# A change to a kernel

A Trainium2 kernel in raw Bass. Each change is traced through the code before it is run; then its result is given, and at the end why.

## The inputs

From the reference program:

~~~python
D_MODEL = 1024
BATCH = 1
SEQ = 512
DEPTH = 1
DEC_BATCH = 8
DEC_SEQ = 1
PAST_LEN = 2048
PAGE_SIZE = 128
N_HEADS = 16
HEAD_DIM = 64
N_KV_HEADS = 4
GROUP = N_HEADS // N_KV_HEADS
WINDOW = 128
BLOCK = 128
ROPE_THETA = 500000.0
ROPE_DIM = HEAD_DIM // 4
Q_WIDTH = N_HEADS * HEAD_DIM
KV_WIDTH = N_KV_HEADS * HEAD_DIM
POOL_WINDOWS = (2, 4, 8, 16)
POOL_GROUPS = 4
POOL_WIDTH = D_MODEL // 2
POOL_GROUP_DIM = POOL_WIDTH // POOL_GROUPS
POOL_STATE = max(POOL_WINDOWS) - 1
N_MEM = 256
MEM_HEADS = 4
MEM_HEAD_DIM = 64
MEM_WIDTH = MEM_HEADS * MEM_HEAD_DIM
N_BRANCHES = 3
IN_SIZES = (Q_WIDTH, KV_WIDTH, KV_WIDTH, POOL_WIDTH, MEM_WIDTH, N_BRANCHES * D_MODEL)
IN_WIDTH = sum(IN_SIZES)
N_EXPERT_GROUPS = 4
EXPERTS_PER_GROUP = 4
N_EXPERTS = N_EXPERT_GROUPS * EXPERTS_PER_GROUP
TOP_K_INNER = 2
D_EXPERT = 512
ALPHA = (2.0 * DEPTH) ** 0.25
BETA = (8.0 * DEPTH) ** -0.25
LN_EPS = 1e-5
kernel_name = 'hybrid_swa_pool_memxattn_hmoe_step'
~~~

The reference program's inputs, by name, type and shape:

~~~text
x_prompt: float32 [1, 512, 1024]
x_sample: float32 [8, 1, 1024]
cache_win_k: float32 [1, 8, 128, 4, 64]
cache_win_v: float32 [1, 8, 128, 4, 64]
state_pool: float32 [1, 8, 15, 512]
cache_mem_k: float32 [1, 8, 256, 4, 64]
cache_mem_v: float32 [1, 8, 256, 4, 64]
mem_prompt: float32 [1, 256, 1024]
w_in: float32 [1, 1024, 5376]
sinks: float32 [1, 16]
w_pool_mix: float32 [1, 4, 128, 128]
pool_scale: float32 [1, 512]
w_mem_k: float32 [1, 1024, 256]
w_mem_v: float32 [1, 1024, 256]
w_branch_a: float32 [1, 1024, 1024]
w_branch_b: float32 [1, 512, 1024]
w_branch_c: float32 [1, 256, 1024]
w_out: float32 [1, 1024, 1024]
ln1_g: float32 [1, 1024]
ln1_b: float32 [1, 1024]
w_group: float32 [1, 1024, 4]
b_group: float32 [1, 4]
w_router: float32 [1, 1024, 4, 4]
b_router: float32 [1, 4, 4]
w_gate: float32 [1, 16, 1024, 512]
w_up: float32 [1, 16, 1024, 512]
w_down: float32 [1, 16, 512, 1024]
ln2_g: float32 [1, 1024]
ln2_b: float32 [1, 1024]
~~~

## The kernel

This version passes the check below. Parts that the changes do not touch are left out, as marked.

~~~python
from contextlib import ExitStack
import concourse.bass as bass
from concourse import mybir
F32 = mybir.dt.float32
F32R = mybir.dt.float32r
I32 = mybir.dt.int32
BF16 = mybir.dt.bfloat16
ALU = mybir.AluOpType
ACT = mybir.ActivationFunctionType
AX = mybir.AxisListType
P = 128
D = 1024
KD = D // P
# ... lines 14 to 16 left out
TT = 5
TR = T // TT
# ... lines 19 to 25 left out
NE = NG * EG
DE = 512
CAP = P
# ... lines 29 to 39 left out
C_ID, C_ROT, C_COS, C_SIN, C_MASK = 0, 128, 256, 776, 1296
C_POOL, C_UP, C_ONE, C_I4, C_I16, C_B1, C_TOK, C_BM, C_I8, C_END = (
    1552, 1616, 1720, 1848, 1852, 1868, 1884, 1889, 1897, 1905)
NCH = NE + NOVER
G_LT, G_BK, G_CH, G_ROW, G_END = 0, 256, 272, 272 + NCH + 1, 272 + NCH + 1 + CAP
Q_SINK, Q_SINKR, Q_PSC, Q_BIAS, Q_END = 0, 16, 17, 21, 41
def decoder_step(nc, a, o):
    ctx = ExitStack()
    with ctx:
        def sem(name):
            return ctx.enter_context(nc.semaphore(name))
        def at(name, offset, shape, dt=F32):
            return nc.alloc_sbuf_tensor_at(name, shape, dt, offset=offset)
        RING, X, Z, OAL = 16512, 74880, 109120, 142400
        OB, OC, ML, CON, PRM, VV, TAIL = 159040, 175680, 184000, 200640, 208320, 211200, 222464
        SL = MPW * 4
# ... lines 56 to 70 left out
        con = at("con", CON, [P, C_END])
# ... lines 72 to 91 left out
        stat = at("stat", TAIL + 512, [P, 2, 8, 4])
        nsink = at("nsink", TAIL + 768, [P, 17])
        kvrow = at("kvrow", TAIL + 1024, [P, 512])
# ... lines 95 to 100 left out
        srow = at("srow", TAIL + 3072, [P, 264])
        scol = at("scol", TAIL + 4160, [P, P + NS])
        pcol = at("pcol", TAIL + 4704, [P, P])
        pnew = at("pnew", TAIL + 5216, [P, P])
        sstat = at("sstat", TAIL + 5728, [P, 16])
        qsp = at("qsp", TAIL + 5792, [P, 2, 2, NS, GRP])
        cqp = at("cqp", TAIL + 6304, [P, 2, 2, NS])
        kns = at("kns", TAIL + 6432, [P, 2, NS])
        urow = at("urow", TAIL + 3072, [P, 512])
# ... lines 110 to 113 left out
        hall = at("hall", RING + 2 * SL, [TR, TT, D])
# ... lines 115 to 117 left out
        lnb = at("lnb", VV + 4096, [P, D])
        lstat = [at(f"lstat{s}", VV + 8192 + s * 128, [P, 32]) for s in range(2)]
        R0 = ML
        K0 = VV + 8448
        K1 = TAIL + 5120
        gb16 = at("gb16", TAIL, [2 * KD, P])
        wgb = at("wgb", K1, [P, 2, KD, 20])
        brow = at("brow", K1 + 1280, [P, 20])
        l1stat = [at(f"l1stat{t}", TAIL + t * 96, [P, 24]) for t in range(TT)]
# ... lines 127 to 133 stand in the diff
        rankc = at("rankc", K1 + 640, [TR, TT, NE])
        tokm = at("tokm", K1 + 1152, [TR, 2, TT])
        both = rt("both", 11, [TR, TT, NE], BF16)
        upperb, onesb = at("upperb", K0 + 1216, [TR, TR], BF16), at("onesb", K0 + 1440, [TR, TR], BF16)
        m1, m2, i1, i2 = (rt(n, 12 + k, [TR, TT]) for k, n in enumerate(("m1", "m2", "i1", "i2")))
        w12 = at("w12", K0, [TR, 2, TT])
        picked = at("picked", R0 + 18 * 320, [TR, 2, TT, NE])
# ... lines 141 to 147 stand in the diff
        chunkr = at("chunkr", R0 + 47 * 320, [TR, 2, TT, NE], F32R)
        chunkw = at("chunkw", R0 + 40 * 320, [TR, 2, TT, NE])
        rowhot = at("rowhot", TAIL, [TR, 2, TT, CAP], F32R)
        ove = at("ove", K0 + 128, [P, 16], I32)
        slots = at("slots", K0 + 192, [P, NCH], I32)
        dest = at("dest", K0 + 288, [P, NCH], I32)
        wslot = at("wslot", K0 + 384, [P, NCH])
        spare = at("spare", K0 + 480, [P, NCH])
# ... lines 156 to 163 left out
        bhot = at("bhot", B0, [TR, 2, TT, CAP], F32R)
# ... lines 165 to 175 left out
        xethi = at("xethi", E0 + 4096, [P, KD, P], F32R)
        xetlo = at("xetlo", E0 + 8192, [P, KD, P], F32R)
        xethi1 = at("xethi1", E0 + 22528, [P, KD, P], F32R)
        xetlo1 = at("xetlo1", TAIL, [P, KD, P], F32R)
# ... lines 180 to 184 left out
        yout = [at("yout0", E0 + 22528, [P, D]), at("yout1", TAIL, [P, D])]
# ... lines 186 to 188 left out
        pick = [at(f"pick{q}", CON + 4 * c, [P, TT, TR], F32R) for q, c in enumerate((C_COS, C_SIN))]
        hthi2 = at("hthi2", E0 + 4096, [P, 4, P], F32R)
        htlo2 = at("htlo2", E0 + 8192, [P, 4, P], F32R)
        iotar = at("iotar", TAIL + 6432, [P, TR])
        destf = at("destf", TAIL + 6848, [P, 2])
        fsum, fmean, fsq, fvar, froot, fadj, frstd, fshift = (
            at(f"fln{n}", TAIL + 4096 + 32 * n, [P, TT]) for n in range(8))
# ... lines 196 to 198 left out
        ps = ctx.enter_context(nc.psum_tensor("ps", [P, 8, 512], F32))
# ... lines 200 to 230 left out
        h_ps, h_sum, h_stat, h_root, h_fac, h_nrm, h_gain, h_done, h_last, h_sent = (sem(n) for n in (
            "h_ps", "h_sum", "h_stat", "h_root", "h_fac", "h_nrm", "h_gain", "h_done", "h_last", "h_sent"))
        ht_ps, ht_out, lg_ps, lg_out = sem("ht_ps"), sem("ht_out"), sem("lg_ps"), sem("lg_out")
        rc_in, rd, gd_ok, dist_ok, r_exp, both_ok, rank_ps, list_ok, over_ok = (sem(n) for n in (
            "rc_in", "rd", "gd_ok", "dist_ok", "r_exp", "both_ok", "rank_ps", "list_ok", "over_ok"))
        slot_ps, slot_ok, wslot_ok = sem("slot_ps"), sem("slot_ok"), sem("wslot_ok")
# ... lines 237 to 239 left out
        slc_ok, xet_ps, xet_hi, xet_lo = (sem(n) for n in ("slc_ok", "xet_ps", "xet_hi", "xet_lo"))
        xe_in, y_sent = [sem(f"xe_in{q}") for q in range(2)], sem("y_sent")
# ... lines 242 to 245 left out
        f_init, f_again, f_sum, f_sq, f_stat, f_root, f_fac, f_nrm, f_gain, f_done, f_last, f_sent = (sem(n) for n in (
            "f_init", "f_again", "f_sum", "f_sq", "f_stat", "f_root", "f_fac", "f_nrm", "f_gain", "f_done", "f_last",
# ... lines 248 to 273 left out
        def both_dims(src, n):
            return src.rearrange("p (a n) -> p a n", a=1).broadcast_to([TR, TT, n])
# ... lines 276 to 281 left out
        def _(sp):
# ... lines 283 to 287 left out
            def piece(n, src, width, first=False):
                if not first:
# ... lines 290 to 320 left out
            def half_cache(dst, src, q, arrived):
                for t in range(2):
                    sp.dma_start(dst[q][:, :, :].rearrange("p (b t) d -> p b t d", t=2)[:, :, t, :],
                                 src[:, 4 * q:4 * q + 4, t, :]).then_inc(arrived, 16)
# ... lines 325 to 356 left out
            sp.dma_start(lng[:, :], a["ln1_g"].broadcast_to([P, D])).then_inc(ln_in, 16)
            sp.dma_start(lnb[:, :], a["ln1_b"].broadcast_to([P, D])).then_inc(ln_in, 16)
# ... lines 359 to 365 left out
            def expert_piece(n, s, src, first=False):
                if not first:
                    sp.wait_ge(ehi_ok, n + 1 - ER)
                    sp.wait_ge(elo_ok, n + 1 - ER)
                sp.dma_start(eraw[s][:, :], src).then_inc(eraw_in[s], 16)
            wg = a["w_gate"].rearrange("e (p h k) n -> e h p (k n)", h=2, k=4)
            wu = a["w_up"].rearrange("e (p h k) n -> e h p (k n)", h=2, k=4)
            wd = a["w_down"].rearrange("e (p h k) n -> e h p (k n)", h=2, k=2)
            def of(w, e, h):
                return w[bass.ds(e, 1), h].rearrange("a p n -> (a p) n")
            for n in range(2):
                sp.wait_ge(hi_split, N_O + 3 + n)
                sp.wait_ge(lo_split, N_O + 3 + n)
                expert_piece(n, n, wg[0, n], True)
            sp.wait_ge(h_sum, TT + 1)
            sp.dma_start(rcon[:, :], a["route_consts"]).then_inc(rc_in, 16)
            expert_piece(2, 2, wu[0, 0], True)
            for n in range(2):
# ... lines 384 to 397 stand in the diff
                expert_piece(12 + n, n, wu[2, n])
            for n in range(2):
                expert_piece(14 + n, 2 + n, wd[1, n])
            def weights(e, odd):
                n = 6 * odd - 2
                for k, w in enumerate((wg, wg, wu, wu)):
                    expert_piece(6 * e - 2 + k, (n + k) % ER, of(w, e, k % 2))
                for k in range(2):
                    expert_piece(6 * e + 2 + k, (n + 4 + k) % ER, of(wd, e - 1, k))
# ... lines 407 to 410 left out
            for k in range(2):
                expert_piece(6 * NE - 2 + k, ER - 2 + k, wd[NE - 1, k])
            sp.wait_ge(xet_ps, NE)
# ... lines 414 to 416 left out
            def sums(t, arrived):
                sp.dma_start(res[t][:, :], f_dram[t * TR:t * TR + TR, :]).then_inc(arrived, 16)
            for t in range(TT):
                sums(t, eraw_in[t])
            sp.dma_start(lng[:, :], a["ln2_g"].broadcast_to([P, D])).then_inc(ln_in, 16)
            sp.dma_start(lnb[:, :], a["ln2_b"].broadcast_to([P, D])).then_inc(ln_in, 16)
            sp.wait_ge(over_ok, 1)
            n_over = sp.value_load(ove[0:1, 8:9], min_val=0, max_val=NOVER)
            with sp.If(n_over > 0):
                with sp.Fori(0, NOVER) as j:
                    e = sp.value_load(ove[0:1, bass.ts(j, 1)], min_val=0, max_val=NE - 1)
                    with sp.If(j < n_over):
                        for k, w in enumerate((wg, wg, wu, wu, wd, wd)):
# ... lines 430 to 444 left out
        def _(ac):
# ... lines 446 to 448 left out
            def split(n, s, width, arrived, first=False, out=None):
                ac.wait_ge(raw_in[s], arrived)
                if not first:
                    ac.wait_ge(piece_used, n - 1)
                ac.activation(whi[s][:, 0:width] if out is None else out, raw[s][:, 0:width], ACT.Copy)\
# ... lines 454 to 650 left out
            for t in range(TT):
# ... lines 652 to 658 left out
                ac.activation(hall[:, t, :], hall[:, t, :], ACT.Identity, bias=ls[:, 20:21], scale=ls[:, 18:19])\
                  .then_inc(h_nrm, 1)
            def esplit(n, s, arrived, first=False):
                ac.wait_ge(eraw_in[s], arrived)
                if not first:
                    ac.wait_ge(e_used, n - 2)
                ac.activation(ehi[s % 3][:, :], eraw[s][:, :], ACT.Copy).then_inc(ehi_ok, 1)
            def xet(c, hi=xethi):
                ac.wait_ge(xet_ps, c + 1)
                ac.activation(hi[:, :, :].rearrange("p (a k) c -> p a (k c)", a=2), ps[:, 4:6, :], ACT.Copy)\
                  .then_inc(xet_hi, 1)
# ... lines 670 to 675 left out
            def y_copy(c, q, ready, sent=None):
                ac.wait_ge(e_used, ready)
                if sent is not None:
# ... lines 679 to 688 left out
            def expert(i, odd, y=True, more=True):
                e = 2 * i + odd
                def piece(e, k):
                    esplit(6 * e + k, 6 * odd + k, 16 * i + 16)
                piece(e, 0)
                if y:
                    y_copy(e - 2, odd, 6 * e - 2, None if y == "first" else 16 * (e - 3))
# ... lines 696 to 700 left out
                if more:
                    xet(e + 1)
# ... lines 703 to 709 left out
            esplit(0, 0, 16, True)
            esplit(1, 1, 16, True)
            ac.wait_ge(gd_ok, 1)
            ac.activation(gd[:, :, :], gd[:, :, :], ACT.Exp).then_inc(r_exp, 1)
# ... lines 714 to 716 left out
            esplit(2, 2, 16, True)
            xet(0)
            esplit(3, 3, 16)
            gated(0, 2)
            xet(1, xethi1)
            esplit(4, 4, 16)
            esplit(5, 5, 16)
            expert(0, 1, False)
            ac.wait_ge(wslot_ok, 1)
            for odd in range(2):
                expert(1, odd, "first")
# ... lines 728 to 737 left out
            with ac.If(n_over > 0):
                ac.wait_ge(wslot_ok, 2)
                with ac.Fori(0, NOVER) as j:
                    with ac.If(j < n_over):
                        n, c = 6 * j + 6 * NE, j + NE
                        xet(c)
                        arrived = 16 * j + 16 * (NE // 2 + 1)
                        for k in range(4):
                            esplit(n + k, 6 + k, arrived)
                        gated(c, n + 2)
                        for k in range(4, 6):
                            esplit(n + k, 6 + k, arrived)
# ... lines 750 to 780 left out
        def _(pe):
# ... lines 782 to 793 left out
            def product(outs, parts, start=True, stop=True, first=False):
                for n, out in enumerate(outs):
                    for k, (sh, sl, mh, ml) in enumerate(parts):
                        if first and n == 0:
# ... lines 798 to 811 left out
            def z_piece(n, s, first=False):
                pe.wait_ge(lo_split, n + 1)
                for u in range(2):
                    if not first:
                        pe.wait_ge(z_out, 2 * n + u - 1)
                    last = product(tokens(u), [(cols(whi[s], 8 * u + k), cols(wlo[s], 8 * u + k), xk(xhi, k), xk(xlo, k))
                                               for k in range(KD)], first=first and u == 0)
# ... lines 819 to 897 left out
            PRODUCTS = ((None, None, KD),) * 3 + ((oahi, oalo, 8), (obhi, oblo, 4), (ochi, oclo, 2))
            def block_of(n):
                return (A, n) if n < MT // 2 else (B, n - MT // 2)
            def merge(i, products=range(6), first=False):
                for u in products:
                    hi, lo, nk = PRODUCTS[u]
# ... lines 904 to 906 left out
                    if first:
# ... lines 908 to 927 left out
                    for half in range(2):
                        for k in range(nk):
# ... lines 930 to 934 left out
                            else:
                                mh, ml = by_half(hi[:, k, :])[half], by_half(lo[:, k, :])[half]
# ... lines 937 to 992 left out
            def sample(i):
# ... lines 994 to 1015 left out
                if i == S_PV:
                    pe.wait_ge(sw_act, 3)
                    pe.wait_ge(winv_in, 16)
                    for p in range(2):
                        out = ps[:, 7, 3 * P + 64 * p:3 * P + 64 * p + 64]
                        pe.matmul(out, v[0:NS, NB, p * P:p * P + P], pnew[0:NS, 64 * p:64 * p + 64],
                                  start=p == 0, stop=False, skip_group_check=True)
                if S_PV <= i <= S_OUT:
                    for p in range(2):
                        out = ps[:, 7, 3 * P + 64 * p:3 * P + 64 * p + 64].rearrange("q (a b j) -> q a b j", a=2, b=NS)
                        prob = pcol[:, 64 * p:64 * p + 64].rearrange("q (a b j) -> q a b j", a=2, b=NS)
                        for b in range(2 * (i - S_PV), 2 * (i - S_PV) + 2):
                            last = pe.matmul(out[:, :, b, :], cach_v[:, b, p * P:p * P + P], prob[:, :, b, :],
                                             start=False, stop=b == NS - 1, skip_group_check=True)
# ... lines 1030 to 1160 left out
            def turn(t, half=None):
                if half is None:
# ... lines 1163 to 1167 left out
                for k in range(KD) if half is None else range(4 * half, 4 * half + 4):
                    last = pe.transpose(ps[:, 4 + k // 4, (k % 4) * TR:(k % 4) * TR + TR],
                                        hall[:, t, k * P:k * P + P], ident[0:TR, 0:TR])
# ... lines 1171 to 1189 left out
            halves_of_last()
            turn(TT - 1, 1)
            logits(TT - 1)
            pe.wait_ge(both_ok, 1)
            flat = both[:, :, :].rearrange("p t n -> p (t n)")
            pe.matmul(ps[0:TR, 7, 0:TT * NE], upperb[:, :], flat, start=True, stop=False, skip_group_check=True)
            for u in range(TT):
                last = pe.matmul(ps[0:TR, 7, (u + 1) * NE:(TT + 1) * NE].rearrange("p (t n) -> p t n", n=NE),
# ... lines 1198 to 1227 stand in the diff
                        pe.matmul(ps[:, bank, :], hi[:, k, :], ehi[s[j]][:, w], start=k == 0, stop=False)
                        pe.matmul(ps[:, bank, :], lo[:, k, :], ehi[s[j]][:, w], start=False, stop=False)
                        last = pe.matmul(ps[:, bank, :], hi[:, k, :], elo[s[j]][:, w], start=False, stop=k == KD - 1)
                    last.then_inc(e_used, 1)
            def hidt(c, first=False):
                pe.wait_ge(hid_ok, c + 1)
                if not first:
                    pe.wait_ge(hidt_hi, c)
# ... lines 1236 to 1240 left out
            def down(c, n, s, first=False, taken=None, bank=2, hi=hthi, lo=htlo, between=None):
                pe.wait_ge(hidt_hi, c + 1)
                pe.wait_ge(hidt_lo, c + 1)
                if not first:
                    pe.wait_ge(y_out, c if taken is None else taken)
                for j in range(2):
                    pe.wait_ge(elo_ok, n + j + 1)
                    for q in range(2):
                        f = 2 * j + q
                        for h in range(2):
                            w = slice(q * D + h * 512, q * D + h * 512 + 512)
                            pe.matmul(ps[:, bank + h, :], hi[:, f, :], ehi[s[j]][:, w], start=f == 0, stop=False)
                            pe.matmul(ps[:, bank + h, :], lo[:, f, :], ehi[s[j]][:, w], start=False, stop=False)
                            last = pe.matmul(ps[:, bank + h, :], hi[:, f, :], elo[s[j]][:, w], start=False, stop=f == 3)
                    last.then_inc(e_used, 1)
                    if j == 0 and between is not None:
                        hidt(between)
            def expert(i, odd, first=False, more=True, hi=xethi, lo=xetlo):
                e = 2 * i + odd
                pe.wait_ge(xet_hi, e + 1)
                pe.wait_ge(xet_lo, e + 1)
                wide(6 * e - 2, (1, 2), 0, free=(act_ok, e), hi=hi, lo=lo)
# ... lines 1263 to 1276 stand in the diff
                expert(i, 1)
            expert(NE // 2 - 1, 0)
            expert(NE // 2 - 1, 1, more=False)
            pe.wait_ge(act_ok, NE)
            pe.wait_ge(hid_ok, NE)
            down(NE - 1, 6 * NE - 2, (1, 2), taken=ADDED, bank=0, hi=hthi2, lo=htlo2)
            pe.wait_ge(over_ok, 1)
            n_over = pe.value_load(ove[0:1, 8:9], min_val=0, max_val=NOVER)
# ... lines 1285 to 1291 stand in the diff
                for n in range(2 * TT):
                    last = pe.matmul(ps[:, 7, 2 * P:2 * P + NOVER], bhot[:, n // TT, n % TT, :].bitcast(F32),
                                     bonw[:, n // TT, n % TT, :], start=n == 0, stop=n == 2 * TT - 1)
                last.then_inc(slot_ps, 1)
                pe.wait_ge(y_hi, 3)
                pe.wait_ge(y_lo, 3)
                with pe.Fori(0, NOVER) as j:
                    with pe.If(j < n_over):
                        n, c = 6 * j + 6 * NE, j + NE
                        xet(c, 0, 16 * j + 16 * (NE // 2) + 16)
                        pe.wait_ge(xet_hi, c + 1)
                        pe.wait_ge(xet_lo, c + 1)
                        wide(n, (0, 1), 0, free=(act_ok, c))
                        wide(n + 2, (2, 0), 1, free=(hid_ok, c))
# ... lines 1306 to 1333 left out
        def _(ve):
            ve.wait_ge(xt_hi, 1)
            ve.tensor_tensor(xlo[:, 0:KD * T].rearrange("p (k t) -> p k t", k=KD)[:, :, SEQ:T],
                             ps[:, 3, 0:KD * NS].rearrange("p (k t) -> p k t", k=KD),
                             xhi[:, 0:KD * T].rearrange("p (k t) -> p k t", k=KD)[:, :, SEQ:T].bitcast(F32),
                             ALU.subtract).then_inc(xt_lo, 1)
            def split(n, s, width, first=False, out=None, hi=None):
                ve.wait_ge(hi_split, n + 1)
                if not first:
                    ve.wait_ge(piece_used, n - 1)
                ve.tensor_tensor(wlo[s][:, 0:width] if out is None else out, raw[s][:, 0:width],
                                 (whi[s][:, 0:width] if hi is None else hi).bitcast(F32), ALU.subtract)\
                  .then_inc(lo_split, 1)
            for k in range(KD):
# ... lines 1348 to 1350 left out
                ve.tensor_tensor(xlo[:, k * T:k * T + SEQ], ps[:, 4 + k % 4, :], xhi[:, k * T:k * T + SEQ].bitcast(F32),
                                 ALU.subtract).then_inc(xt_lo, 1)
# ... lines 1353 to 1359 left out
            for k in range(4):
                ve.wait_ge(mix_hi, k + 1)
                ve.scalar_tensor_tensor(halves(oblo[:, k, :]), pair(k % 2), prm[:, Q_PSC + k:Q_PSC + k + 1],
                                        halves(obhi[:, k, :].bitcast(F32)), ALU.mult, ALU.subtract).then_inc(mix_lo, 1)
                if k % 2:
                    for m in range(k - 1, k + 1):
                        ve.wait_ge(xt_hi, KD + 2 + m)
                        ve.tensor_tensor(mtlo[:, 2 * m:2 * m + 2, :], ps[:, 4 + m, :].rearrange("p (k m) -> p k m", k=2),
                                         mthi[:, 2 * m:2 * m + 2, :].bitcast(F32), ALU.subtract).then_inc(xt_lo, 1)
# ... lines 1369 to 1387 left out
            def scaled(g):
# ... lines 1389 to 1392 left out
                if kind == "swa":
                    w = P if b == 0 else 2 * P
                    mask = con[:, C_MASK + 2 * P - w:C_MASK + 2 * P].rearrange("p (a w) -> p a w", a=1)
                    ve.scalar_tensor_tensor(probs[s][:, :, 0:w], src[:, :, 0:w], SCALE, mask.broadcast_to([P, GRP, w]),
# ... lines 1397 to 1423 left out
            def rest(g):
                kind, b, h = groups[g]
                ve.wait_ge(o_hi, g + 1)
                if kind == "swa":
                    r, p = 64 * (h % 2), h // 2
                    dst = (slice(r, r + 64), slice(4 * p, 4 * p + 4), slice(b * P, b * P + P))
                    ve.tensor_tensor(oalo[dst], ps[r:r + 64, 6, :].rearrange("p (j q) -> p j q", j=4),
                                     oahi[dst].bitcast(F32), ALU.subtract).then_inc(o_lo, 1)
# ... lines 1432 to 1435 left out
            def quadrants(dst, src, head):
                for r in range(2):
                    rows = slice(64 * r, 64 * r + 64)
                    last = ve.tensor_tensor(dst[rows], src[rows, r], head[rows].bitcast(F32), ALU.subtract)
# ... lines 1440 to 1493 left out
            def half_split(j, half):
# ... lines 1495 to 1497 left out
                last = ve.tensor_tensor(wlo[n % 2][:, c], raw[n % 2][:, c], whi[n % 2][:, c].bitcast(F32), ALU.subtract)
# ... lines 1499 to 1537 left out
            def wo_split(j):
                n = N_O + j
                split(n, n % 2, PW, True, out=wolo[:, 2 * j:2 * j + 2, :].rearrange("p k n -> p (k n)"),
                      hi=wohi[:, 2 * j:2 * j + 2, :].rearrange("p k n -> p (k n)"))
            def merge(i, more, first=False):
                if more:
                    split(2 * i + N_G + 2, N_G % 2, MPW)
                if not first:
# ... lines 1546 to 1564 left out
                ve.tensor_tensor(mlo[:, bass.ds(i, 1), :].rearrange("p a c -> p (a c)"), mval[:, :],
                                 mhi[:, bass.ds(i, 1), :].rearrange("p a c -> p (a c)").bitcast(F32),
                                 ALU.subtract).then_inc(m_lo, 1)
            merge(0, True, True)
            ve.wait_ge(fold_ps, 1)
            for n in range(2):
                ve.tensor_tensor(wgb[:, n, :, :], wrt[:, :, :],
                                 ps[:, 7, KD * n:KD * n + KD].rearrange("p (k a) -> p k a", a=1).broadcast_to([P, KD, 20]),
# ... lines 1573 to 1579 left out
            ve.scalar_tensor_tensor(wrt[:, :, :], ps[:, 7, 64:84].rearrange("p (a n) -> p a n", a=1).broadcast_to([P, KD, 20]),
# ... lines 1581 to 1603 left out
            def link(ins):
                count[0] += 1
                ins.then_inc(rd, 1)
                ve.wait_ge(rd, count[0])
# ... lines 1608 to 1614 left out
            def summed(t, cols):
                ve.scalar_tensor_tensor(hall[:, t, cols], xrow[t % 2][:, cols], ALPHA,
# ... lines 1617 to 1620 left out
            for t in range(TT - 1):
# ... lines 1622 to 1630 left out
                spread(hall[:, t, :], l1stat[t][0:TR], h_stat, 4 * t)
# ... lines 1632 to 1635 left out
            x, ls = hall[:, t, :], l1stat[t][0:TR]
# ... lines 1637 to 1650 left out
            ve.wait_ge(h_root, t + 1)
            for n in range(4):
                factor(n, ls, h_fac, 4 * t)
            logit(TT - 1)
            ve.wait_ge(rd, count[0])
            def esplit(n, s, first=False):
                ve.wait_ge(ehi_ok, n + 1)
                if not first:
# ... lines 1659 to 1664 stand in the diff
            link(ve.tensor_reduce(gm[:, :], lg[:, :, 0:4], AX.X, ALU.max))
            ve.tensor_tensor(gd[:, :, :], lg[:, :, 0:4], over(gm, 4), ALU.subtract).then_inc(gd_ok, 1)
            link(ve.tensor_tensor(gk[:, :, :], lg[:, :, 0:4], over(gm, 4), ALU.is_lt))
            link(ve.scalar_tensor_tensor(gk[:, :, :], gk[:, :, :], 100.0, i4, ALU.mult, ALU.add))
            link(ve.tensor_reduce(gi[:, :], gk[:, :, :], AX.X, ALU.min))
            link(ve.tensor_tensor(gk[:, :, :], i4, over(gi, 4), ALU.not_equal))
            link(ve.scalar_tensor_tensor(em[:, :, :].rearrange("p t (g e) -> p t g e", g=4),
                                         gk[:, :, :].rearrange("p t (g a) -> p t g a", a=1).broadcast_to([TR, TT, 4, 4]),
                                         NEG, lg[:, :, 4:20].rearrange("p t (g e) -> p t g e", g=4), ALU.mult, ALU.add))
            def best(value, index, onehot):
                link(ve.tensor_reduce(value[:, :], em[:, :, :], AX.X, ALU.max))
                link(ve.tensor_tensor(cd[:, :, :], em[:, :, :], over(value, NE), ALU.is_lt))
                link(ve.scalar_tensor_tensor(cd[:, :, :], cd[:, :, :], 100.0, i16, ALU.mult, ALU.add))
                link(ve.tensor_reduce(index[:, :], cd[:, :, :], AX.X, ALU.min))
                link(ve.tensor_tensor(onehot, i16, over(index, NE), ALU.is_equal))
            best(m1, i1, picks[:, 0])
            link(ve.scalar_tensor_tensor(em[:, :, :], picks[:, 0], NEG, em[:, :, :], ALU.mult, ALU.add))
            best(m2, i2, picks[:, 1])
            ve.tensor_tensor(both[:, :, :], picks[:, 0], picks[:, 1], ALU.add).then_inc(both_ok, 1)
# ... lines 1684 to 1691 stand in the diff
                return x.rearrange("p (c t n) -> p c t n", c=1, t=1).broadcast_to([TR, c, TT, n])
# ... lines 1693 to 1715 stand in the diff
            ve.scalar_tensor_tensor(dest[:, 0:NE], found, float(T), spare[:, 0:NE], ALU.add, ALU.add).then_inc(slot_ok, 1)
            ve.wait_ge(r_exp, 2)
            link(ve.tensor_reduce(gs[:, :], gd[:, :, :], AX.X, ALU.add))
            link(ve.tensor_scalar(m1[:, :], m2[:, :], 1.0, ALPHA, ALU.add, ALU.mult))
            link(ve.tensor_tensor(m1[:, :], m1[:, :], gs[:, :], ALU.mult))
            link(ve.reciprocal(w12[:, 0, :], m1[:, :]))
# ... lines 1722 to 1734 stand in the diff
                    link(ve.scalar_tensor_tensor(oc[:, :], tots[:, :], float(CAP * m), oc[:, :], ALU.is_gt, ALU.add))
                link(ve.tensor_tensor(ocl[:, :, :], oc[:, :].rearrange("p (a e) -> p a e", a=1).broadcast_to([TR, NE, NE]),
                                      ltri[:, :, :], ALU.mult))
                link(ve.tensor_reduce(excl[:, :], ocl[:, :, :], AX.X, ALU.add))
                link(ve.tensor_tensor(incl[:, :], excl[:, :], oc[:, :], ALU.add))
                link(ve.tensor_tensor(ovf[:, :, :],
                                      con[0:TR, C_I8:C_I8 + 8].rearrange("p (j a) -> p j a", a=1).broadcast_to([TR, 8, NE]),
                                      incl[:, :].rearrange("p (a e) -> p a e", a=1).broadcast_to([TR, 8, NE]), ALU.is_ge))
# ... lines 1743 to 1745 left out
            def overflow_lists():
                for t in range(2):
                    ve.wait_ge(eraw_in[t], F_IN)
                link(ve.tensor_scalar(bchunk[:, :, :], rankc[:, :, :], float(CAP), None, ALU.is_ge))
                for m in range(2, TT):
                    link(ve.scalar_tensor_tensor(bchunk[:, :, :], rankc[:, :, :], float(CAP * m), bchunk[:, :, :], ALU.is_ge,
                                                 ALU.add))
                link(ve.scalar_tensor_tensor(brank[:, :, :], bchunk[:, :, :], float(-CAP), rankc[:, :, :], ALU.mult, ALU.add))
                link(ve.tensor_tensor(bpicked[:, :, :, :], picks[:, :, :, :], twice(brank), ALU.mult))
                link(ve.tensor_reduce(bplace[:, :, :], bpicked[:, :, :, :], AX.X, ALU.add))
                link(ve.tensor_tensor(bpick[:, :, :], bchunk[:, :, :],
                                      excl[:, :].rearrange("p (t n) -> p t n", t=1).broadcast_to([TR, TT, NE]), ALU.add))
# ... lines 1758 to 1761 left out
                link(ve.tensor_tensor(bon[:, :, :, :], along(con[0:TR, C_I8:C_I8 + NOVER], NOVER), wider(bidx[:, :, :], NOVER),
                                      ALU.is_equal))
                ve.tensor_tensor(bonr[:, :, :, :], bon[:, :, :, :], wider(tokm[:, :, :], NOVER), ALU.mult)
                ve.tensor_tensor(bonw[:, :, :, :], bon[:, :, :, :], wider(w12[:, :, :], NOVER), ALU.mult)
                ve.wait_ge(slot_ps, 3)
                ve.tensor_tensor(bhot[:, :, :, :], along(ps[0:TR, 7, 3 * P:4 * P], CAP), wider(bplace[:, :, :], CAP),
                                 ALU.is_equal).then_inc(list_ok, 1)
                ve.wait_ge(slot_ps, 4)
                found, cols = ps[:, 7, P:P + NOVER], slice(NE, NCH)
                ve.tensor_scalar(slots[:, cols], found, -1.0, float(T), ALU.min, ALU.add)
# ... lines 1772 to 1782 stand in the diff
                ve.tensor_tensor(act[:, :], ps[:, 0, :], sig[:, :], ALU.mult).then_inc(act_ok, 1)
            def hidden(c, ready, first=False):
                ve.wait_ge(e_used, ready)
                ve.wait_ge(act_ok, c + 1)
                if not first:
                    ve.wait_ge(hidt_ps, c)
                ve.tensor_tensor(hid[:, :], ps[:, 1, :], act[:, :], ALU.mult).then_inc(hid_ok, 1)
            def hidt(c):
                ve.wait_ge(hidt_hi, c + 1)
                ve.tensor_tensor(htlo[:, :, :].rearrange("p j c -> p (j c)"), ps[:, 6, :],
                                 hthi[:, :, :].rearrange("p j c -> p (j c)").bitcast(F32), ALU.subtract)\
                  .then_inc(hidt_lo, 1)
            def expert(i, odd, more=True):
                e = 2 * i + odd
                def piece(e, k):
                    esplit(6 * e + k, 6 * odd + k)
# ... lines 1799 to 1805 left out
                if more:
                    xet(e + 1)
                piece(e, 4)
                if not more:
                    ve.wait_ge(hidt_hi, e + 1)
                    ve.tensor_tensor(htlo2[:, :, :].rearrange("p j c -> p (j c)"), ps[:, 6, :],
                                     hthi2[:, :, :].rearrange("p j c -> p (j c)").bitcast(F32), ALU.subtract)\
                      .then_inc(hidt_lo, 1)
                piece(e, 5)
            def y_tail(q, halves):
                n = D // halves
                for h in range(halves):
                    ve.wait_ge(y_hi, q + h + 1)
# ... lines 1819 to 1825 stand in the diff
            esplit(4, 4)
            esplit(5, 5)
            hidden(0, 4, True)
            expert(0, 1)
            overflow_count()
            with ve.Fori(1, NE // 2 - 1) as i:
                expert(i, 0)
                expert(i, 1)
# ... lines 1834 to 1839 left out
            with ve.If(n_over > 0):
                overflow_lists()
                with ve.Fori(0, NOVER) as j:
                    with ve.If(j < n_over):
                        n, c = 6 * j + 6 * NE, j + NE
                        xet(c)
                        for k in range(4):
                            esplit(n + k, 6 + k)
                        silu(c)
                        for k in range(4, 6):
                            esplit(n + k, 6 + k)
# ... lines 1851 to 1890 left out
            def shifted(t):
                ve.wait_ge(f_gain, 4)
                ve.scalar_tensor_tensor(wide2(res[t]), pair_of(t), frstd[0:TR, t:t + 1], wide2(lnb), ALU.mult, ALU.add)\
# ... lines 1894 to 1920 left out
        def _(gp):
# ... lines 1922 to 1933 left out
            def link(ins):
                count[0] += 1
                ins.then_inc(pool_step, 1)
                gp.wait_ge(pool_step, count[0])
            link(gp.tensor_copy(pext[:, :, :, PST], z[:, ZU:ZU + 4, SEQ:T]))
            for g, w in enumerate(POOL_W):
# ... lines 1940 to 1953 left out
                gp.tensor_tensor(pooled[:, g, :], src[:, 0:T], z[:, ZU + g, :], ALU.subtract).then_inc(pooled_in, 1)
# ... lines 1955 to 1966 left out
            for g, (kind, b, h) in enumerate(groups):
                s, w = g % 2, P if kind == "swa" and b == 0 else 2 * P
                gp.wait_ge(sc_rec, g + 1)
                gp.tensor_tensor(probs[s][:, :, 0:w], probs[s][:, :, 0:w],
                                 stat[:, s, 6, :].rearrange("p (j w) -> p j w", w=1).broadcast_to([P, GRP, w]), ALU.mult)\
# ... lines 1972 to 1976 left out
            for t in range(TT):
                x = hall[:, t, :]
                if t < TT - 1:
                    gp.wait_ge(h_nrm, t + 1)
                    gp.tensor_tensor(x, x, lng[0:TR, :], ALU.mult).then_inc(h_gain, 1)
                    gp.wait_ge(h_gain, t + 1)
                    gp.tensor_tensor(x, x, lnb[0:TR, :], ALU.add).then_inc(h_done, 1)
                    gp.wait_ge(h_done, t + 1)
                else:
                    gp.wait_ge(h_last, 2)
                gp.dma_start(h_dram[t * TR:t * TR + TR, :], x).then_inc(h_sent, 16)
                gp.dma_start(f_dram[t * TR:t * TR + TR, :], x).then_inc(f_init, 16)
# ... lines 1989 to 2000 stand in the diff
                gp.sem_inc(slc_seen, 1)
            def scatter(c):
                if c:
                    gp.wait_ge(y_sent, 16 * c)
                else:
                    gp.wait_ge(slot_ok, 2)
                    gp.wait_ge(f_init, 16 * TT)
                gp.wait_ge(y_out, c + 1)
                send(dest[:, c:c + 1], c % 2)
# ... lines 2010 to 2016 stand in the diff
                    for q in range(2):
                        for t in range(TT):
                            last = gp.tensor_scalar(pick[q][:, t, :], iotar[:, :], float(TR * t), destf[:, q:q + 1],
                                                    ALU.add, ALU.is_equal)
                        last.then_inc(pick_ok, 1)
                if c >= 4:
                    scatter(c - 4)
# ... lines 2024 to 2027 left out
            with gp.If(n_over > 0):
                gp.wait_ge(slot_ok, 3)
                with gp.Fori(0, NOVER) as j:
                    with gp.If(j < n_over):
                        c = j + NE
                        gp.wait_ge(xe_in[0], 16 * j + 16 * (NE // 2))
                        gp.wait_ge(xet_ps, c)
# ... lines 2035 to 2038 left out
                        gp.indirect_dma_start(out=xe[0][:, :], out_offset=None, in_=h_dram,
                                              in_offset=bass.IndirectOffsetOnAxis(ap=slotc[:, :], axis=0))\
                          .then_inc(xe_in[0], 16)
# ... lines 2042 to 2051 left out
            gp.tensor_tensor(res[0][:, :], res[0][:, :], lnb[0:TR, :], ALU.add).then_inc(f_done, 1)
            for t in range(1, 3):
                gp.wait_ge(f_gain, 2 * t - 1)
                gp.tensor_tensor(res[t][:, :], res[t][:, :], lnb[0:TR, :], ALU.add).then_inc(f_done, 1)
def constants():
# ... lines 2057 to 2074 left out
    c[:, C_MASK:C_MASK + 2 * P] = np.where((k <= P + i) & (k >= i), 0.0, NEG)
# ... lines 2076 to 2082 left out
    c[:, C_B1:C_B1 + NE] = np.arange(NE) * CAP
# ... lines 2084 to 2087 left out
    g[:, G_LT:G_LT + NE * NE] = np.tril(np.ones((NE, NE)), -1).reshape(-1)
    g[:, G_BK:G_BK + NE] = (NE - 1 - np.arange(NE)) * CAP
    g[:, G_CH:G_CH + NCH + 1] = np.arange(NCH + 1) * CAP
    g[:, G_ROW:G_ROW + CAP] = np.arange(CAP)
    return c, g
def kernel(**inputs):
# ... lines 2094 to 2111 left out
    params = np.concatenate([
        np.broadcast_to(sinks, (P, NH)),
        sinks.reshape(NKV, 1, GRP).repeat(NS, 1).reshape(P, 1),
        x["pool_scale"][0].reshape(4, P).T,
        np.broadcast_to(np.concatenate([x["b_group"][0], x["b_router"][0].reshape(-1)]), (P, 20)),
    ], 1)
    w_route = np.concatenate([x["w_group"][0], x["w_router"][0].reshape(D, NE)], 1)
    data = {
        "consts": constants()[0],
        "route_consts": constants()[1],
        "params": params,
        "x_prompt": x["x_prompt"].reshape(SEQ, D),
        "x_sample": x["x_sample"].reshape(NS, D),
# ... lines 2125 to 2157 left out
~~~

## The check

Each version is built for the chip and then run in the instruction-level simulator with its race detector on. The run must end, and the outputs must be finite and agree with the reference within bounds. A version can fail by a data race, a semaphore race, a deadlock, NaN or inf, wrong values, a read of memory that it has not written, or a refusal by the build. The simulator fills memory that was never written with NaN and refuses most reads of bytes that still belong to an earlier tile.

## Change 1, to the kernel above

~~~diff
--- before.py
+++ after.py
@@ -127,7 +127,8 @@
         def rt(name, k, shape, dt=F32):
             return at(name, R0 + k * 320, shape, dt)
         lg = at("lg", TAIL + 512, [TR, TT, 20])
-        gm, gd, gs = rt("gm", 2, [TR, TT]), rt("gd", 3, [TR, TT, 4]), rt("gs", 4, [TR, TT])
+        gm, gd, gs = rt("gm", 2, [TR, TT]), rt("gd", 29, [TR, TT, 4]), rt("gs", 30, [TR, TT])
+        place0, hot0 = rt("place0", 31, [TR, TT]), rt("hot0", 21, [TR, TT, CAP])
         gi, gk = rt("gi", 5, [TR, TT]), rt("gk", 6, [TR, TT, 4])
         em, cd = rt("em", 7, [TR, TT, NE]), rt("cd", 8, [TR, TT, NE])
         picks = at("picks", K1, [TR, 2, TT, NE])
@@ -141,7 +142,7 @@
         slotf = rt("slotf", 20, [TR, 2, TT])
         oc, excl, incl = (at(n, K1 + 960 + 64 * i, [TR, NE]) for i, n in enumerate(("oc", "excl", "incl")))
         tots = at("tots", K1 + 1216, [TR, NE])
-        ltri = at("ltri", TAIL + 4096, [TR, NE, NE])
+        ltri = at("ltri", CON + 4 * C_MASK, [TR, NE, NE])
         ocl = at("ocl", K0 + 1216, [TR, NE, NE])
         ovf, ovi = at("ovf", K0 + 1216, [TR, 8, NE]), at("ovi", K1 + 1280, [TR, 8])
         rcon = at("rcon", R0 + 34 * 320, [P, G_END])
@@ -384,14 +385,14 @@
                 expert_piece(6 + n, 6 + n, wu[1, n], True)
             sp.wait_ge(h_done, TT - 1)
             sp.wait_ge(h_last, 2)
+            expert_piece(3, 3, wu[0, 1], True)
+            expert_piece(8, 8, wd[0, 0], True)
             sp.wait_ge(h_sent, 16 * TT)
-            expert_piece(3, 3, wu[0, 1], True)
-            sp.wait_ge(xe_in[0], 16)
             sp.wait_ge(f_init, 16 * TT)
+            sp.wait_ge(xet_ps, 1)
             for n in range(2):
                 expert_piece(4 + n, 4 + n, wg[1, n], True)
-            for n in range(2):
-                expert_piece(8 + n, 8 + n, wd[0, n], True)
+            expert_piece(9, 9, wd[0, 1], True)
             expert_piece(10, 10, wg[2, 0], True)
             expert_piece(11, 11, wg[2, 1], True)
             for n in range(2):
@@ -1198,30 +1199,42 @@
                                  onesb[:, :], both[:, u:u + 1, :].broadcast_to([TR, TT - u, NE]),
                                  start=False, stop=u == TT - 1, skip_group_check=True)
             last.then_inc(rank_ps, 1)
+            pe.wait_ge(list_ok, 1)
+            pe.wait_ge(h_done, TT - 1)
+            for t in range(TT):
+                if t == TT - 1:
+                    pe.wait_ge(h_last, 2)
+                for k in range(KD):
+                    last = pe.matmul(ps[:, 4 + k // 4, (k % 4) * P:(k % 4) * P + P],
+                                     hall[:, t, :].rearrange("p (c k) -> p k c", k=KD)[:, k, :], hot0[:, t, :],
+                                     start=t == 0 and k % 4 == 0, stop=t == TT - 1, skip_group_check=True)
+            last.then_inc(xet_ps, 1)
             for n in range(2 * TT):
                 if n % TT == 0:
-                    pe.wait_ge(list_ok, n // TT + 1)
+                    pe.wait_ge(list_ok, n // TT + 2)
                 last = pe.matmul(ps[:, 6, P:P + NE], rowhot[:, n // TT, n % TT, :], chunkr[:, n // TT, n % TT, :],
                                  start=n == 0, stop=n == 2 * TT - 1)
             last.then_inc(slot_ps, 1)
-            pe.wait_ge(list_ok, 3)
-            for n in range(2 * TT):
-                last = pe.matmul(ps[:, 7, P:P + NE], rowhot[:, n // TT, n % TT, :].bitcast(F32),
-                                 chunkw[:, n // TT, n % TT, :], start=n == 0, stop=n == 2 * TT - 1)
-            last.then_inc(slot_ps, 1)
-            def xet(c, q, arrived, first=False):
+            def weight_list():
+                pe.wait_ge(list_ok, 4)
+                for n in range(2 * TT):
+                    last = pe.matmul(ps[:, 7, P:P + NE], rowhot[:, n // TT, n % TT, :].bitcast(F32),
+                                     chunkw[:, n // TT, n % TT, :], start=n == 0, stop=n == 2 * TT - 1)
+                last.then_inc(slot_ps, 1)
+            def xet(c, q, arrived):
                 pe.wait_ge(xe_in[q], arrived)
-                if not first:
-                    pe.wait_ge(xet_hi, c)
-                    pe.wait_ge(xet_lo, c)
+                pe.wait_ge(xet_hi, c)
+                pe.wait_ge(xet_lo, c)
                 for k in range(KD):
                     last = pe.transpose(ps[:, 4 + k // 4, (k % 4) * P:(k % 4) * P + P],
                                         xe[q][:, :].rearrange("p (c k) -> p k c", k=KD)[:, k, :], ident)
                 last.then_inc(xet_ps, 1)
-            def wide(n, s, bank, first=False, free=None, hi=xethi, lo=xetlo):
+            def wide(n, s, bank, first=False, free=None, hi=xethi, lo=xetlo, between=None):
                 if free is not None:
                     pe.wait_ge(*free)
                 for j in range(2):
+                    if j and between is not None:
+                        between()
                     pe.wait_ge(elo_ok, n + j + 1)
                     for q in range(4):
                         k, w = 4 * j + q, slice(q * 512, q * 512 + 512)
@@ -1263,14 +1276,13 @@
                 hidt(e - 1, first)
                 wide(6 * e, (0, 1), 1, free=(hid_ok, e), hi=hi, lo=lo)
                 if more:
-                    xet(e + 1, 1 - odd, 16 * (i + odd) + 16)
+                    xet(e + 1, odd, 16 * i + 16)
                 down(e - 1, 6 * e + 2, (2, 0), first, between=None if more else e)
-            xet(0, 0, 16, True)
             pe.wait_ge(xet_hi, 1)
             pe.wait_ge(xet_lo, 1)
             wide(0, (0, 1), 0)
-            xet(1, 1, 16)
-            wide(2, (2, 0), 1)
+            weight_list()
+            wide(2, (2, 0), 1, between=lambda: xet(1, 0, 16))
             expert(0, 1, True, hi=xethi1, lo=xetlo1)
             with pe.Fori(1, NE // 2 - 1) as i:
                 expert(i, 0)
@@ -1285,7 +1297,7 @@
             with pe.If(n_over > 0):
                 pe.matmul(ps[:, 7, 3 * P:4 * P], con[:, C_ONE:C_ONE + P], pdiag[:, :], start=True, stop=True)\
                   .then_inc(slot_ps, 1)
-                pe.wait_ge(list_ok, 4)
+                pe.wait_ge(list_ok, 5)
                 for n in range(2 * TT):
                     pe.matmul(ps[:, 7, P:P + NOVER], bhot[:, n // TT, n % TT, :], bonr[:, n // TT, n % TT, :],
                               start=n == 0, stop=n == 2 * TT - 1)
@@ -1659,6 +1671,11 @@
                     ve.wait_ge(e_used, n - 2)
                 ve.tensor_tensor(elo[s % 3][:, :], eraw[s][:, :], ehi[s % 3][:, :].bitcast(F32), ALU.subtract)\
                   .then_inc(elo_ok, 1)
+            def xet(c, hi=xethi, lo=xetlo):
+                ve.wait_ge(xet_hi, c + 1)
+                ve.tensor_tensor(lo[:, :, :].rearrange("p (a k) c -> p a (k c)", a=2), ps[:, 4:6, :],
+                                 hi[:, :, :].rearrange("p (a k) c -> p a (k c)", a=2).bitcast(F32), ALU.subtract)\
+                  .then_inc(xet_lo, 1)
             def over(x, n):
                 return x[:, :].rearrange("p (t a) -> p t a", a=1).broadcast_to([TR, TT, n])
             i4, i16 = both_dims(con[0:TR, C_I4:C_I4 + 4], 4), both_dims(con[0:TR, C_I16:C_I16 + 16], 16)
@@ -1684,8 +1701,6 @@
             ve.wait_ge(ln_in, 32)
             ve.wait_ge(h_nrm, TT)
             ve.tensor_tensor(x, x, lng[0:TR, :], ALU.mult).then_inc(h_last, 1)
-            ve.wait_ge(h_last, 1)
-            ve.tensor_tensor(x, x, lnb[0:TR, :], ALU.add).then_inc(h_last, 1)
             def wider(x, n):
                 return x.rearrange("p c (t a) -> p c t a", a=1).broadcast_to([TR, x.shape[1], TT, n])
             def along(x, n, c=2):
@@ -1693,23 +1708,32 @@
             def twice(x):
                 return x[:, :, :].rearrange("p (a t) n -> p a t n", a=1).broadcast_to([TR, 2, TT, NE])
             ve.wait_ge(rank_ps, 1)
+            ve.wait_ge(rc_in, 16)
             rank = ps[0:TR, 7, 0:TT * NE].rearrange("p (t n) -> p t n", t=TT)
+            row = rcon[0:TR, G_ROW:G_ROW + CAP]
+            link(ve.scalar_tensor_tensor(place0[:, :], rank[:, :, 0], 1.0, both[:, :, 0], ALU.add, ALU.mult))
+            ve.scalar_tensor_tensor(hot0[:, :, :], row.rearrange("p (t n) -> p t n", t=1).broadcast_to([TR, TT, CAP]), 1.0,
+                                    place0[:, :].rearrange("p (t a) -> p t a", a=1).broadcast_to([TR, TT, CAP]),
+                                    ALU.add, ALU.is_equal).then_inc(list_ok, 1)
+            ve.wait_ge(h_last, 1)
+            ve.tensor_tensor(x, x, lnb[0:TR, :], ALU.add).then_inc(h_last, 1)
             total = ps[0:TR, 7, TT * NE:TT * NE + NE]
             link(ve.tensor_tensor(picked[:, :, :, :], picks[:, :, :, :],
                                   rank.rearrange("p (a t) n -> p a t n", a=1).broadcast_to([TR, 2, TT, NE]), ALU.mult))
             link(ve.tensor_reduce(slotf[:, :, :], picked[:, :, :, :], AX.X, ALU.add))
             ve.tensor_tensor(chunkr[:, :, :, :], picks[:, :, :, :], wider(tokm[:, :, :], NE), ALU.mult)
-            ve.wait_ge(rc_in, 16)
-            row = rcon[0:TR, G_ROW:G_ROW + CAP]
             for c in range(2):
                 ve.tensor_tensor(rowhot[:, c:c + 1, :, :], along(row, CAP, 1), wider(slotf[:, c:c + 1, :], CAP),
                                  ALU.is_equal).then_inc(list_ok, 1)
             ve.tensor_tensor(m2[:, :], m2[:, :], m1[:, :], ALU.subtract).then_inc(dist_ok, 1)
             link(ve.tensor_tensor(pdiag[:, :], ident, rcon[:, G_ROW:G_ROW + CAP], ALU.mult))
             link(ve.tensor_reduce(prow[:, :], pdiag[:, :], AX.X, ALU.add))
+            esplit(0, 0, True)
+            esplit(1, 1, True)
             ve.wait_ge(slot_ps, 1)
             found = ps[:, 6, P:P + NE]
             ve.tensor_scalar(slots[:, 0:NE], found, -1.0, float(T), ALU.min, ALU.add).then_inc(slot_ok, 1)
+            xet(0)
             link(ve.tensor_scalar(spare[:, 0:NE], found, 0.0, prow[:, 0:1], ALU.is_ge, ALU.mult))
             ve.scalar_tensor_tensor(destf[:, :], found[:, ADDED:NE], float(T), spare[:, ADDED:NE], ALU.add, ALU.add)
             ve.tensor_copy(iotar[:, :], rcon[:, G_ROW:G_ROW + TR])
@@ -1722,13 +1746,11 @@
             link(ve.tensor_tensor(w12[:, 1, :], m2[:, :], w12[:, 0, :], ALU.mult))
             link(ve.tensor_copy(rankc[:, :, :], rank))
             link(ve.tensor_copy(tots[:, :], total))
+            link(ve.tensor_copy(ltri[:, :, :], rcon[0:TR, G_LT:G_LT + NE * NE].rearrange("p (a e) -> p a e", a=NE)))
             ve.tensor_tensor(chunkw[:, :, :, :], picks[:, :, :, :], wider(w12[:, :, :], NE), ALU.mult).then_inc(list_ok, 1)
-            esplit(0, 0, True)
+            esplit(2, 2, True)
             ve.wait_ge(slot_ps, 2)
             ve.tensor_copy(wslot[:, 0:NE], ps[:, 7, P:P + NE]).then_inc(wslot_ok, 1)
-            link(ve.tensor_copy(ltri[:, :, :], rcon[0:TR, G_LT:G_LT + NE * NE].rearrange("p (a e) -> p a e", a=NE)))
-            esplit(1, 1, True)
-            esplit(2, 2, True)
             def overflow_count():
                 link(ve.tensor_scalar(oc[:, :], tots[:, :], float(CAP), None, ALU.is_gt))
                 for m in range(2, TT):
@@ -1772,11 +1794,6 @@
                 ve.tensor_copy(wslot[:, cols], ps[:, 7, 2 * P:2 * P + NOVER]).then_inc(wslot_ok, 1)
                 link(ve.tensor_scalar(spare[:, cols], found, 0.0, prow[:, 0:1], ALU.is_ge, ALU.mult))
                 ve.scalar_tensor_tensor(dest[:, cols], found, float(T), spare[:, cols], ALU.add, ALU.add).then_inc(slot_ok, 1)
-            def xet(c, hi=xethi, lo=xetlo):
-                ve.wait_ge(xet_hi, c + 1)
-                ve.tensor_tensor(lo[:, :, :].rearrange("p (a k) c -> p a (k c)", a=2), ps[:, 4:6, :],
-                                 hi[:, :, :].rearrange("p (a k) c -> p a (k c)", a=2).bitcast(F32), ALU.subtract)\
-                  .then_inc(xet_lo, 1)
             def silu(c):
                 ve.wait_ge(sig_ok, c + 1)
                 ve.wait_ge(hid_ok, c)
@@ -1819,7 +1836,6 @@
                     src = ps[:, (2, 0)[q]:(2, 0)[q] + 2, :].rearrange("p a n -> p (a n)")[:, h * n:h * n + n]
                     ve.scalar_tensor_tensor(ylo[q][:, h * n:h * n + n], src, wslot[:, ADDED + q:ADDED + q + 1],
                                             yhi[q][:, h * n:h * n + n].bitcast(F32), ALU.mult, ALU.subtract).then_inc(y_lo, 1)
-            xet(0)
             esplit(3, 3)
             silu(0)
             xet(1, xethi1, xetlo1)
@@ -1989,12 +2005,14 @@
             gp.wait_ge(slot_ok, 1)
             gp.wait_ge(h_sent, 16 * TT)
             def gather(c):
-                q = c % 2
-                if c >= 2:
-                    gp.wait_ge(xe_in[q], 16 * (c // 2))
+                q = 1 - c % 2
+                if c >= 3:
+                    gp.wait_ge(xe_in[q], 16 * ((c - 1) // 2))
                     gp.wait_ge(xet_ps, c - 1)
-                if c == 1:
+                if c == 2:
                     gp.wait_ge(xe_in[0], 16)
+                    gp.wait_ge(xet_ps, 1)
+                    gp.wait_ge(f_init, 16 * TT)
                 gp.indirect_dma_start(out=xe[q][:, :], out_offset=None, in_=h_dram,
                                       in_offset=bass.IndirectOffsetOnAxis(ap=slots[:, c:c + 1], axis=0))\
                   .then_inc(xe_in[q], 16)
@@ -2010,7 +2028,7 @@
             def send(rows, q):
                 gp.indirect_dma_start(out=f_dram, out_offset=bass.IndirectOffsetOnAxis(ap=rows, axis=0),
                                       in_=yout[q][:, :], in_offset=None, compute_op=ALU.add).then_inc(y_sent, 16)
-            for c in range(NE):
+            for c in range(1, NE):
                 gather(c)
                 if c == 2:
                     gp.wait_ge(slot_ok, 2)
~~~

### Trace

1. Hunks in diff order.
 - `gd`, `gs` move to slots 29 and 30; `place0` (31) and `hot0` (21, [104,5,128] F32) are new.
 - `ltri` moves onto `C_MASK`.
 - SP loads pieces 3 and 8 before `h_sent`, and pieces 4, 5, 9, 10, 11 after `f_init` and `xet_ps` 1.
 - PE forms expert 0's input in banks 4 and 5 from `hall` and `hot0`. The `list_ok` waits shift by one, `weight_list` comes after `wide(0)`, and `xet(1)` sits inside `wide(2)`.
 - PE experts use `xet(e + 1, odd, 16 * i + 16)`, and the overflow wait becomes `list_ok` 5.
 - DVE: `xet` is defined earlier, `hot0` is built before the last `lnb` add, `esplit(0)`, `esplit(1)` and `xet(0)` come earlier, and the `ltri` copy comes before `list_ok` 4.
 - Pool: `q = 1 - c % 2`, gathers start at 1, and c = 2 has new waits.

2. Space. R0 = 184000. `hot0` starts at 184000 + 6720 = 190720 and takes 5·128·4 = 2560 bytes, ending at 193280, exactly slot 29. `place0` is at 193920 and `rcon` at 194880. `slotf` in slot 20 ends below `hot0`. `ltri` takes 16·16·4 = 1024 bytes at `C_MASK`, whose 256 columns are 1024 bytes. `pick` uses only the COS and SIN columns, 520 each, so it ends where the mask begins. The printed mask reader is attention on DVE, far earlier on the same queue. No printed name collides.

3. Is `hot0` correct? `place0 = (rank + 1) * both` is 0 for tokens not sent to expert 0. `hot0 = (row + 1 == place0)` with row 0..127 matches only rank = row. Rank 128 and above matches nothing, as with `rowhot`. `rank` is the value that `slotf` compares directly with `row`, so the offset agrees. `both` is bf16 holding 0 or 1. One operand is in PSUM and the other in SBUF, which VectorE may read. `link` separates `place0` from its reader. `both` was completed before PE read it, and `rank_ps` covers that. `rc_in` is waited before `row` is read.

4. The new matmuls. `lhsT` is `hall[p, c*8+k]`, M = 128, K = 104; `rhs` is `hot0[p, t, j]`, N = 128. The output is [c, j] = row j's value at c*8+k, which is the layout of the old transpose. Start flags: at t = 0, k = 0 clears bank 4 and k = 4 clears bank 5. k = 1..3 and 5..7 find clear bits and overwrite; t = 1..4 accumulate. The Trainium skill's PSUM page gives this idiom for groups on disjoint columns of one bank. Unfilled columns become 0 instead of a gathered row. They are finite, and their weight and destination handling is unchanged.

5. Readiness of `hall`. t = 0..3 waits `h_done` 4 and t = 4 waits `h_last` 2. DVE raises `h_last` 2 after `hot0`, which needs only `rank_ps` and `rc_in`; PE issued the rank product earlier. No cycle arises. The DMA copies only read `hall`. Overwriting by pieces 4 and 5 waits `xet_ps` 1 and `f_init` 80. Are pieces 3 and 8 safe before `h_sent`? The old piece 3 did not wait for `f_init`, whose DMA reads all of `hall`, so passing code suggests, without proving it, that the slot lies outside `hall`. Piece 8's address is in left-out lines; it stays unproved.

6. List counts. `list_ok`: 1 is `hot0`, 2 and 3 the `rowhot` halves, 4 `chunkw`, 5 `bhot`. PE waits 1, then 0+2 and 1+2, then 4, then 5. `slot_ps` remains 1, 2, 3, 4. Bank 7 is rewritten by `weight_list` only after `list_ok` 4, which follows DVE's copies into `rankc` and `tots`. Bank 6 holds `found` until the next printed PE user, the expert transposes, which wait on `hid_ok`; DVE raises that after its reads.

7. Gather by hand. c=1: q 0, after `slot_ok` 1 and `h_sent` 80. c=2: q 1, waits `xe_in[0]` 16, `xet_ps` 1, `f_init` 80. c=3: q 0, waits `xe_in[0]` 16·1 and `xet_ps` 2, so PE has read chunk 1. c=4: q 1, waits 16·1 and `xet_ps` 3. c=15: q 0, waits 16·7 = 112, matching seven earlier gathers. Each queue has one gather outstanding per semaphore. PE: e=1 takes c=2 with q=1 at 16; e=2 (i=1) takes c=3 with q=0 at 32; e=3 takes c=4 with q=1 at 32; e=14 (i=7) takes c=15 with q=0 at 128. Overflow j=0: Pool waits 128, PE waits 144. Eight gathers give 128 and the ninth gives 144.

8. Circular waits at the start. ACT: esplit 0, esplit 1, Exp on `gd`, a second `r_exp` in left-out lines, esplit 2, `xet(0)`. DVE raises `gd_ok` and `dist_ok` before `esplit(0)`. `slot_ps` 1 is issued before `wide(0)`. DVE `xet(0)` waits `xet_hi` 1, and ACT's route to it needs no later DVE step. PE `wide(0)` needs `elo_ok` 1 and 2, both before. `weight_list` needs `list_ok` 4, which DVE reaches without `wide(0)`. DVE then does `esplit(2)`, waits `slot_ps` 2, and does `esplit(3)` after ACT saw `e_used` 1. In `wide(2)`, `xet(1)` waits for the first gather; `elo_ok` 4 comes before DVE waits for `sig_ok`. It runs through.

9. The early `xet(0)` frees the pipeline sooner: can ACT's `sig` write overtake DVE's read of `gd` or `gs`? `gated(0, 2)` follows `e_used` 2, and that no longer implies that DVE passed the `gs` reduction. The addresses of `sig`, `act` and `hid` are left out. The move off slots 3 and 4 fits `xetlo` covering them, and nothing printed puts `sig` on slot 29 or 30. This stays open on unseen lines.

10. Other early overwrites. `xethi1` (ACT) and `xetlo1` (over `rowhot`) follow PE's `xet(1)`, which comes after `weight_list`. That one waits `list_ok` 4, after the `ltri` copy out of `rcon`. `rowhot`, `chunkr` and `chunkw` are therefore finished with. `ltri` no longer lies under `rowhot`, so its copy before `slot_ps` 2 is harmless. PE `xet(1)` rewrites banks 4 and 5 after `xet_hi` 1 and `xet_lo` 1.

11. Weighing. All printed counts meet, and the values agree. The riskiest new access is PE reading `hall` directly while its space is about to be reused; `sp.wait_ge(xet_ps, 1)` closes it for pieces 4 and 5. What remains is a possible race through unseen addresses (piece 8, `sig` against `gd`). The forecast is that the version should pass.

Verdict before the run: it passes the check (chance of passing: 77 in 100).

### Result

The version passed the check. It also gave the right result on a Trainium2 chip.

## Why change 1 passed

A near version read memory that it had not written, or went out of bounds:

~~~text
RuntimeError: Attempt to read data for sbuf tensor rowhot_163 (id: 120) accessed memory that's potentially conflicting with
  - ltri_156 (line 52, 
~~~

From that version to this one:

~~~diff
--- before.py
+++ after.py
@@ -143,5 +143,5 @@
         oc, excl, incl = (at(n, K1 + 960 + 64 * i, [TR, NE]) for i, n in enumerate(("oc", "excl", "incl")))
         tots = at("tots", K1 + 1216, [TR, NE])
-        ltri = at("ltri", TAIL + 4096, [TR, NE, NE])
+        ltri = at("ltri", CON + 4 * C_MASK, [TR, NE, NE])
         ocl = at("ocl", K0 + 1216, [TR, NE, NE])
         ovf, ovi = at("ovf", K0 + 1216, [TR, 8, NE]), at("ovi", K1 + 1280, [TR, 8])
~~~

The easiest place to break was the moved copy `link(ve.tensor_copy(ltri[:, :, :], ...))`. It now runs before DVE raises `list_ok` to 4, and `weight_list` reads all of `rowhot` only after `pe.wait_ge(list_ok, 4)`. `rowhot` at TAIL holds 2·5·128·4 = 5120 bytes per partition. The old `ltri` at TAIL + 4096 takes 16·16·4 = 1024 bytes, exactly the last 1024 of `rowhot`: the second list's t = 3 and t = 4.

In the near version the copy therefore lands in `rowhot` before the weight product reads it, on every schedule. Its message names both buffers: a read of `rowhot` meets memory conflicting with `ltri`. The `weight_list` product is the likely reader, since DVE waits `slot_ps` 1, the end of the first product, before the copy. The passing base kernel kept the old address safe by copying after `ve.wait_ge(slot_ps, 2)`.

Here `ltri = at("ltri", CON + 4 * C_MASK, [TR, NE, NE])` puts it on the mask's 256 columns, also 1024 bytes, whose printed reader is earlier attention work on DVE. The deciding rule comes from the code's byte ranges and the message: a buffer may not be written over bytes that still have a reader.

The trace in hindsight. The forecast was right. Step 10 decided it: `ltri` "no longer lies under `rowhot`, so its copy before `slot_ps` 2 is harmless", with step 2's fit of 1024 bytes into the mask. Step 11 ranked the reads of `hall` as riskiest; the near run shows that the `ltri` overlap was a real one too, and step 10 had closed it. Step 5 rested on inference from passing code for piece 3 and on left-out lines for piece 8. Step 9 rested on the unprinted addresses of `sig` and on a guess about `xetlo`. The simulator pass and the right result on the chip reveal no fault at either place, though one chip run does not exclude a rare race.

To carry over. When a copy into an aliased buffer moves ahead of a semaphore wait that marked the last read of the bytes beneath it, compute both byte ranges and find every later reader; the copy needs that wait, something else that orders it behind those reads, or a new address whose old readers are all finished.
